# A change to a kernel

A Trainium2 kernel in Tile for eight cores. Each change is traced through the code before it is run; then its result is given, and at the end why.

## The inputs

From the reference program:

~~~python
D_MODEL = 1024
BATCH = 1
SEQ = 1024
DEPTH = 1
D_MIX = D_MODEL
DIFF_WIDTH = D_MIX // 2
DIFF_HEADS = 4
DIFF_QK_DIM = 64
DIFF_V_DIM = DIFF_WIDTH // DIFF_HEADS
NSA_WIDTH = D_MIX - DIFF_WIDTH
NSA_HEADS = 8
NSA_HEAD_DIM = NSA_WIDTH // NSA_HEADS
NSA_KV_HEADS = 2
NSA_GROUP = NSA_HEADS // NSA_KV_HEADS
CMP_BLOCK = 32
CMP_STRIDE = 16
CMP_HIDDEN = 256
SEL_BLOCK = 64
SEL_TOPK = 8
N_LOCAL_BLOCKS = 2
FORCE_BONUS = 1000.0
WINDOW = 512
Q_BLOCK = 128
SEL_Q_BLOCK = 32
RMS_EPS = 1e-6
NEG_BIG = -1e30
COL_DIFF_Q = DIFF_HEADS * 2 * DIFF_QK_DIM
COL_DIFF_K = DIFF_HEADS * 2 * DIFF_QK_DIM
COL_DIFF_V = DIFF_WIDTH
COL_DIFF_Z = DIFF_WIDTH
COL_NSA_Q = NSA_WIDTH
COL_NSA_KV = 6 * NSA_KV_HEADS * NSA_HEAD_DIM
COL_NSA_Z = NSA_WIDTH
COL_NSA_GATE = 3 * NSA_HEADS
IN_COLS = COL_DIFF_Q + COL_DIFF_K + COL_DIFF_V + COL_DIFF_Z + COL_NSA_Q + COL_NSA_KV + COL_NSA_Z + COL_NSA_GATE
kernel_name = 'hymba_diffattn_nsa_block'
_drawn_inputs = setup_float32
def setup_float32(seed: int = 0) -> dict:
    key = jax.random.key(0)
    ks = jax.random.split(key, 20)
    f32 = jnp.float32
    nrm = lambda k, shape, s: jax.random.normal(k, shape, f32) * s
    return {
        'x': nrm(ks[0], (BATCH, SEQ, D_MODEL), 1.0),
        'norm_g': 1.0 + nrm(ks[1], (DEPTH, D_MODEL), 0.02),
        'w_in': nrm(ks[2], (DEPTH, D_MODEL, IN_COLS), D_MODEL ** -0.5),
        'diff_q_norm_g': 1.0 + nrm(ks[3], (DEPTH, DIFF_QK_DIM), 0.02),
        'diff_k_norm_g': 1.0 + nrm(ks[4], (DEPTH, DIFF_QK_DIM), 0.02),
        'diff_lambda_q1': nrm(ks[5], (DEPTH, DIFF_QK_DIM), 0.1),
        'diff_lambda_k1': nrm(ks[6], (DEPTH, DIFF_QK_DIM), 0.1),
        'diff_lambda_q2': nrm(ks[7], (DEPTH, DIFF_QK_DIM), 0.1),
        'diff_lambda_k2': nrm(ks[8], (DEPTH, DIFF_QK_DIM), 0.1),
        'diff_subln_g': 1.0 + nrm(ks[9], (DEPTH, DIFF_V_DIM), 0.02),
        'nsa_q_norm_g': 1.0 + nrm(ks[10], (DEPTH, NSA_HEAD_DIM), 0.02),
        'nsa_k_norm_g': 1.0 + nrm(ks[11], (DEPTH, 3, NSA_HEAD_DIM), 0.02),
        'cmp_pos': nrm(ks[12], (DEPTH, 2, CMP_BLOCK, NSA_HEAD_DIM), 0.1),
        'cmp_w1': nrm(ks[13], (DEPTH, 2, CMP_BLOCK * NSA_HEAD_DIM, CMP_HIDDEN), (CMP_BLOCK * NSA_HEAD_DIM) ** -0.5),
        'cmp_b1': nrm(ks[14], (DEPTH, 2, CMP_HIDDEN), 0.01),
        'cmp_w2': nrm(ks[15], (DEPTH, 2, CMP_HIDDEN, NSA_HEAD_DIM), CMP_HIDDEN ** -0.5),
        'w_out': nrm(ks[16], (DEPTH, D_MIX, D_MODEL), D_MIX ** -0.5),
    }
def setup_float32(seed=0):
    import zlib
    import numpy as np
    out = dict(_drawn_inputs(seed))
    spreads = {}
    factors = {'norm_g': 3.926,
     'diff_q_norm_g': 7.458,
     'diff_k_norm_g': 8.0,
     'diff_lambda_q1': 200.0,
     'diff_lambda_q2': 2.972,
     'diff_lambda_k2': 4.558,
     'diff_subln_g': 23.568,
     'nsa_q_norm_g': 8.0,
     'nsa_k_norm_g': 8.0,
     'cmp_pos': 5.695,
     'cmp_b1': 36.641}
    for name, (base, spread) in spreads.items():
        noise = np.random.default_rng([zlib.crc32(name.encode()), seed]).standard_normal(out[name].shape)
        drawn = base * np.exp(spread * noise) if base else spread * noise
        out[name] = __import__('jax').numpy.asarray(drawn.astype(out[name].dtype))
    for name, factor in factors.items():
        out[name] = (out[name] * factor).astype(out[name].dtype)
    return out
def setup_inputs():
    return {k: jnp.asarray(v).astype(jnp.bfloat16) for k, v in setup_float32(0).items()}
~~~

## The kernel

This version passes the check below.

~~~python
import collections
import itertools
from contextlib import ExitStack
import numpy as np
import concourse.bass as bass
import concourse.tile as tile
from concourse import mybir
from concourse.kernels.custom_comms.operand import DstId, remote_transfer
from concourse.libnrt import PhysicalAddress, logical_to_physical_core_id
from concourse.replica_groups import get_dma_mask_from_physical
F16, BF16, F32 = mybir.dt.float16, mybir.dt.bfloat16, mybir.dt.float32
ACT = mybir.ActivationFunctionType
OP = mybir.AluOpType
AX = mybir.AxisListType
EPS = 1e-6
BIG = 32768.0
KA = 128
C_DQ, C_DK, C_DV, C_KSW, C_KCV, C_VSW, C_NQ, C_NZ, C_NG, C_DZ, C_END = (
    0, 256, 512, 768, 896, 1024, 1152, 1408, 1664, 1688, 1944)
T_ID, T_BIG, T_BD, T_C4, T_W4, T_CMP, T_END = 0, 128, 256, 384, 512, 640, 1144
M_W, M_C, M_D, M_END = 0, 128, 640, 1152
NEG = -1e30
def input_shard_spec():
    return {}
def _rows(b0, b1):
    while b0 < b1:
        n = min(b1 - b0, {0: 4, 1: 1, 2: 2, 3: 1}[b0 % 4])
        yield b0, b0 + n
        b0 += n
def _peer(arm, r):
    phys = logical_to_physical_core_id(arm.logical - arm.logical % 8 + r, arm.node_id_4)
    return PhysicalAddress.from_phys(phys, node_id=arm.node_id_4)
def _tables():
    i = np.arange(32)
    s16 = np.zeros((4, 128, T_END), np.float32)
    f32 = np.zeros((4, 128, 120), np.float32)
    msk = np.zeros((4, 128, M_END), np.float32)
    ktn = np.zeros((32, 1024), np.float32)
    posn = (4 * i[None, :] + np.arange(4)[:, None]).reshape(128)
    neg = lambda ok: np.where(ok, 0.0, -BIG)
    bd = np.zeros((128, 128)); bd[:64, :64] = 1; bd[64:, 64:] = 1
    tk = (128 * np.arange(8)[:, None] + posn[None, :]).reshape(1024)
    ktn[0:16] = 1000.0 * (tk[None, :] // 64 == np.arange(16)[:, None])
    ktn[16] = tk
    for j in range(4):
        qpos = 4 * i + j
        s16[j, :, T_ID:T_ID + 128] = np.eye(128)
        s16[j, :, T_BIG:T_BIG + 128] = BIG * np.eye(128)
        s16[j, :, T_BD:T_BD + 128] = bd
        s16[j, :, T_C4:T_C4 + 128] = np.tile(neg(posn[:, None] <= qpos[None, :]), (1, 4))
        s16[j, :, T_W4:T_W4 + 128] = np.tile(neg(posn[:, None] > qpos[None, :]), (1, 4))
        late = np.where(posn[None, :] <= qpos[:, None], 0.0, NEG)
        msk[j, :, M_W:M_W + 128] = np.tile(np.where(posn[None, :] > qpos[:, None], 0.0, NEG), (4, 1))
        msk[j, :, M_C + 384:M_C + 512] = np.tile(late, (4, 1))
        for b in range(4):
            msk[j, 32 * b:32 * b + 32, M_D + 128 * b:M_D + 128 * b + 128] = late
            msk[j, 32 * b:32 * b + 32, M_D + 128 * b + 128:] = NEG
        t = 128 * np.arange(8)[None, :] + qpos[:, None]
        ok = (16 * np.arange(63) + 31)[None, None, :] <= t[:, :, None]
        s16[j, :, T_CMP:T_CMP + 504] = np.broadcast_to(neg(ok)[None], (4, 32, 8, 63)).reshape(128, 504)
        f32[j, :, 0:32] = np.tile(np.eye(32), (4, 1))
        cs, ss = 16 * np.arange(63)[:, None], 64 * np.arange(16)[None, :]
        f32[j, :63, 32:48] = (cs < ss + 64) & (cs + 32 > ss)
        for T in range(2):
            tt = (128 * (4 * T + np.arange(4))[:, None] + qpos[None, :]).reshape(128)
            blk = tt // 64
            jb = np.arange(16)[None, :]
            valid = jb <= blk[:, None]
            forced = valid & ((jb == 0) | (jb >= blk[:, None] - 1))
            f32[j, :, 48 + 16 * T:64 + 16 * T] = valid
            f32[j, :, 80 + 16 * T:96 + 16 * T] = np.where(valid, 0.0, -1.0) + 1000.0 * forced
        f32[j, :, 112] = np.tile(qpos >= 31, 4)
    qn = np.zeros((2, 32, 8, 4, 32), np.float32)
    qd = np.zeros((2, 32, 4, 256), np.float32)
    for g in range(2):
        for h in range(4):
            qn[g, 16, :, h, :] = 2.0 ** -(4 * g + h + 1)
            qd[g, 16, h] = 2.0 ** (-2 * (2 * g + h // 2 + 1))
    h16 = np.float16
    pm = lambda a, dt: np.ascontiguousarray(a.transpose(1, 0, 2)).astype(dt)
    return (pm(s16, h16), pm(f32, np.float32), pm(msk, mybir.dt.np(BF16)), ktn.astype(h16),
            pm(qn.reshape(2, 32, 1024), h16), pm(qd.reshape(2, 32, 1024), h16))
def kernel(tc, ins, outs):
    nc = tc.nc
    t16, t32, tmk, tkn, tqn, tqd = [nc.inline_tensor(a, name=n) for a, n in zip(
        _tables(), ("ctab", "ftab", "mtab", "kntab", "qntab", "qdtab"))]
    x = ins["x"][0]
    w_in = ins["w_in"][0].rearrange("(dt p) c -> p dt c", p=128)
    w_out = ins["w_out"][0]
    out = outs[0][0]
    pid = nc.partition_id()
    jj = pid % 4
    gg = pid // 4
    MM = nc.tensor.matmul
    nc.scalar.preload_act_table_set("natural_log_exp_and_others")
    groups = [list(range(8))]
    with tc.sbuf_pool(name="cst", bufs=1) as cst, tc.sbuf_pool(name="wk", bufs=2) as wk, \
            ExitStack() as stk:
        ps = None
        def T(shape, dt, name):
            return cst.tile(shape, dt, name=name)
        def one_ps(dt=F32, name="one"):
            return ps.tile([128, 512 if dt == F32 else 1024], dt, name=name, tag="one")
        def sm_ps(dt=F32, name="sm"):
            return ps.tile([128, 512 if dt == F32 else 1024], dt, name=name, tag="one")
        def acc_ps(name="acc"):
            return ps.tile([128, 512], F32, name=name, tag="acc", bufs=3)
        sp, ac = nc.sync.dma_start, nc.scalar.dma_start
        ld = nc.gpsimd.dma_start
        xr = x.rearrange("(T q r) d -> q r T d", T=2, r=4)
        xb = T([128, 2, 1024], BF16, "xb")
        wt = cst.tile([128, 8, C_END], BF16, name="wt", tag="w")
        c16 = T([128, T_END], F16, "c16")
        c32 = T([128, 120], F32, "c32")
        cm16 = T([128, M_END], BF16, "cm16")
        pr = T([16, 128], BF16, "pr")
        pr2 = T([9, 128], BF16, "pr2")
        ac(c16[:, 0:T_C4], t16[:, 0, 0:T_C4])
        ac(pr[8:16, :], ins["norm_g"][0].rearrange("(t p) -> t p", p=128))
        posv = ins["cmp_pos"][0].rearrange("v (s r) d -> s r v d", r=4)
        ac(pr[0:8, :].rearrange("s (v d) -> s v d", v=2).unsqueeze(1), posv[:, bass.ds(jj, 1), :, :])
        for Th in range(2):
            sp(xb[:, Th:Th + 1, :], xr[:, bass.ds(jj, 1), Th, :])
        for k, ap in ((0, ins["diff_q_norm_g"][0:1]), (1, ins["diff_k_norm_g"][0:1]),
                      (2, ins["nsa_q_norm_g"][0:1]), (4, ins["nsa_k_norm_g"][0, 0:1])):
            for half in range(2):
                ld(pr2[k:k + 1, 64 * half:64 * half + 64], ap)
        ld(pr2[3:4, :].rearrange("o (v d) -> o v d", v=2), ins["nsa_k_norm_g"][0:1, 1:3])
        ld(pr2[5:9, :], ins["cmp_b1"][0].rearrange("v (h p) -> (v h) p", p=128))
        def wload(dst, n, off):
            sp(wt[:, :, dst:dst + n], w_in[:, :, bass.ds(off, n)])
        g64 = gg * 64
        wload(C_KCV, 64, 2560 + g64)
        wload(C_KCV + 64, 64, 2688 + g64)
        w1 = T([128, 8, 256], BF16, "w1")
        w1v = ins["cmp_w1"][0].rearrange("v (s r d) n -> v d r s n", s=8, r=4, d=64)
        for kv in range(2):
            sp(w1[64 * kv:64 * kv + 64].unsqueeze(1), w1v[kv][:, bass.ds(jj, 1), :, :])
        wload(C_KSW, 64, 2816 + g64)
        wload(C_KSW + 64, 64, 3072 + g64)
        wload(C_VSW, 64, 2944 + g64)
        wload(C_VSW + 64, 64, 3200 + g64)
        wload(C_DK, 256, 512 + gg * 256)
        wload(C_DV, 256, 1024 + gg * 256)
        wload(C_NQ, 256, 2048 + gg * 256)
        wload(C_DQ, 256, gg * 256)
        w2 = T([128, 2, 2, 64], BF16, "w2")
        kS, kW = T([128, 8, 4, 32], F16, "kS"), T([128, 8, 4, 32], F16, "kW")
        kD = T([128, 4, 8, 4, 32], F16, "kD")
        qS, qW = T([128, 8, 4, 32], F16, "qS"), T([128, 8, 4, 32], F16, "qW")
        qD = T([128, 4, 8, 32], F16, "qD")
        fl = lambda ap: ap.rearrange("p b h i -> p (b h i)")
        kSf, kWf = fl(kS[:]), fl(kW[:])
        kDf = kD[:].rearrange("p h b j i -> p h (b j i)")
        qDf = qD[:].rearrange("p h b i -> p h (b i)")
        sgb = T([128, 128], BF16, "sgb")
        lamv = T([128, 4, 64], BF16, "lamv")
        def late_loads(q):
            q(c16[:, T_C4:].unsqueeze(1), t16[:, bass.ds(jj, 1), T_C4:])
            q(cm16[:].unsqueeze(1), tmk[:, bass.ds(jj, 1), :])
            q(w2[:], ins["cmp_w2"][0].rearrange("v (h p) d -> p v h d", p=128))
            q(fl(qW[64:96]).unsqueeze(1), tqn[:, bass.ds(gg, 1), :])
            q(kWf[64:96, :], tkn[:, :])
            q(wt[:, :, C_NZ:C_NZ + 256], w_in[:, :, bass.ds(3328 + gg * 256, 256)])
            q(wt[:, :, C_NG:C_NG + 24], w_in[:, :, 3840:3864])
            for c in range(4):
                q(kDf[64:96, c, :], tkn[:, :])
            q(qD[64:96].rearrange("p h b i -> p (h b i)").unsqueeze(1), tqd[:, bass.ds(gg, 1), :])
            q(wt[:, :, C_DZ:C_DZ + 256], w_in[:, :, bass.ds(1536 + gg * 256, 256)])
            q(c32[:].unsqueeze(1), t32[:, bass.ds(jj, 1), :])
            q(fl(qS[64:96]).unsqueeze(1), tqn[:, bass.ds(gg, 1), :])
            q(kSf[64:96, :], tkn[:, :])
            q(sgb[:], ins["diff_subln_g"][0:1, :].to_broadcast([128, 128]))
            for k, n in enumerate(("diff_lambda_q1", "diff_lambda_k1", "diff_lambda_q2", "diff_lambda_k2")):
                q(lamv[:, k, :], ins[n][0:1, :].to_broadcast([128, 64]))
        epsb = T([128, 2], F32, "epsb")
        nc.vector.memset(epsb[:, 0:1], 64 * EPS)
        nc.vector.memset(epsb[:, 1:2], EPS)
        mC4, mW4 = c16[:, T_C4:T_C4 + 128], c16[:, T_W4:T_W4 + 128]
        mCmp = c16[:, T_CMP:T_CMP + 504]
        ident, bigI, bd64 = c16[:, T_ID:T_ID + 128], c16[:, T_BIG:T_BIG + 128], c16[:, T_BD:T_BD + 128]
        hs = T([128, 4, 64], F16, "hs")
        nc.gpsimd.memset(hs[:, :, 63:64], 0.0)
        e2v = T([128, 2, 2, 65], F16, "e2v")
        e3v = T([128, 2, 2, 129], F16, "e3v")
        nc.vector.memset(e2v[:, :, :, 64:65], 1.0)
        nc.vector.memset(e3v[:, :, :, 128:129], 1.0)
        nc.vector.memset(kDf[96:128, 0:2], 1.0)
        nc.gpsimd.memset(kWf[96:128, :], 1.0)
        nc.gpsimd.memset(fl(qW[96:128]), 0.0)
        nc.gpsimd.memset(kDf[96:128, 2], 1.0)
        nc.gpsimd.memset(kDf[96:128, 3], 1.0)
        nc.gpsimd.memset(qDf[96:128], 0.0)
        nc.gpsimd.memset(fl(qS[96:128]), 0.0)
        nc.gpsimd.memset(kSf[96:128, :], 1.0)
        EN = mybir.EngineType
        STT = nc.vector.scalar_tensor_tensor
        TT = nc.vector.tensor_tensor
        land1 = T([128, 4, 256], F16, "land1")
        land2 = T([128, 4, 256], F16, "land2")
        land3 = T([128, 4, 512], F16, "land3")
        vSW = T([128, 4, 2, 2, 65], F16, "vSW")
        vD = T([128, 4, 2, 2, 129], F16, "vD")
        recv = {n: T([128, w], F16, n) for n, w in (("r0", 512), ("rD1", 256), ("rN1", 256))}
        everys = [T([128, 8, 512], BF16, f"every{k}") for k in range(2)]
        cc = stk.enter_context(tc.collective(
            replica_groups=groups, sems=8,
            shared_outs=[t[:] for t in (land1, land2, land3, vSW, vD, *recv.values(), *everys)]))
        sems = iter(cc.sems)
        pre = ExitStack()
        ps = pre.enter_context(tc.psum_pool(name="pre", bufs=8))
        man = tc.manual_schedule(engines={EN.PE, EN.Activation, EN.DVE})
        man.__enter__()
        gvf = T([128, 16], F32, "gvf")
        gv2 = T([128, 12], F32, "gv2")
        gk = T([128, 4], F32, "gk")
        xT = T([128, 8, 2, 128], F16, "xT")
        ssq = T([128, 2], F32, "ssq")
        rx = T([128, 2], F32, "rx")
        tps = {}
        def xsq(b, dve=False):
            sq = wk.tile([128, 1024], F16, name="sq")
            if dve:
                nc.vector.tensor_tensor_reduce(sq[:], xb[:, b, :], xb[:, b, :], 1.0, 0.0, OP.mult, OP.add, ssq[:, b:b + 1])
            else:
                nc.scalar.activation(sq[:], xb[:, b, :], ACT.Square, accum_out=ssq[:, b:b + 1])
            nc.scalar.activation(rx[:, b:b + 1], ssq[:, b:b + 1], ACT.Ln, bias=epsb[:, 1:2], scale=1.0 / 1024)
            nc.scalar.activation(rx[:, b:b + 1], rx[:, b:b + 1], ACT.Exp, scale=-0.5)
        def xtp(b):
            xs = wk.tile([128, 1024], F16, name="xs")
            nc.vector.tensor_scalar(xs[:], xb[:, b, :], rx[:, b:b + 1], None, OP.mult)
            tp = tps[b] = one_ps(F16, "tp")
            for dt in range(8):
                nc.tensor.transpose(tp[:, dt * 128:dt * 128 + 128], xs[:, dt * 128:dt * 128 + 128], ident)
        def xev(b):
            TT(xT[:, :, b, :], tps[b][:].rearrange("p (t q) -> p t q", t=8),
               gvf[:, 8:16].unsqueeze(2).to_broadcast([128, 8, 128]), OP.mult)
        own = lambda dt: xT[:, dt].rearrange("p b q -> p (b q)")
        def proj(c0, n, rhs, pt=None, k0=0):
            pt = pt or one_ps()
            for k in range(k0, n // 256):
                for dt in range(8):
                    MM(pt[:, 256 * k:256 * k + 256], wt[:, dt, c0 + 128 * k:c0 + 128 * k + 128], rhs(dt), start=dt == 0, stop=dt == 7)
            return pt[:, :n]
        def vproj(c0, n):
            pt = one_ps()
            for t in range(2):
                for dt in range(8):
                    MM(pt[:, n * t:n * t + n], xT[:, dt, t, :], wt[:, dt, c0:c0 + n], start=dt == 0, stop=dt == 7)
            return pt[:, :2 * n]
        def square(pt, n):
            q2 = wk.tile([128, 512], BF16, name="q2")
            nc.scalar.activation(q2[:, :n], pt, ACT.Square)
            return q2
        def rstd(q2, n):
            s_ = one_ps(name="sp")
            MM(s_[:, :n], bd64, q2[:, :n], start=True, stop=True)
            rs = wk.tile([128, 512], F32, name="rs")
            nc.scalar.activation(rs[:, :n], s_[:, :n], ACT.Ln, bias=epsb[:, 0:1])
            nc.scalar.activation(rs[:, :n], rs[:, :n], ACT.Exp, scale=-0.5)
            return rs
        def sigmoid(e):
            nc.vector.tensor_scalar(e, e, 1e18, 1.0, OP.min, OP.add)
            nc.scalar.activation(e, e, ACT.Ln)
            nc.scalar.activation(e, e, ACT.Exp, scale=-1.0)
        def group_gather(land, mine, vland=None, vmine=None):
            sem = next(sems)
            for arm in tc.SwitchCoreId([EN.Pool], n=256):
                me = arm.logical % 8
                sends, vsends = [], []
                for k in range(4):
                    pa = _peer(arm, me - me % 4 + k)
                    reach = get_dma_mask_from_physical(arm.pa.phys, pa.phys)
                    engines = [e for e in range(16) if reach >> e & 1][4 * k:4 * k + 4]
                    to = [DstId(rid=pa.rid, pnc=pa.pnc)]
                    sends.append(remote_transfer(dst_ids=to, dma_engine_mask=sum(1 << e for e in engines),
                                                 remote_sem=sem.sem, src=mine, dst=land[:, me % 4, :]))
                    for b, e in enumerate(engines if vland is not None else ()):
                        r = 32 * (me % 4)
                        vsends.append(remote_transfer(
                            dst_ids=to, dma_engine_mask=1 << e, remote_sem=sem.sem,
                            src=vmine[32 * b:32 * b + 32].rearrange("p t h d -> p (t h d)"),
                            dst=vland[r:r + 32, b].rearrange("p t h d -> p (t h d)")))
                cc.remote_dma_fused(sends)
                if vsends:
                    cc.remote_dma_fused(vsends)
            if vland is None:
                cc.wait_inc(sem, 16, acquire=[land[:]])
            else:
                cc.wait_inc(sem, 32, acquire=[land[:], vland[:]])
        def gather_first(land, mine):
            sem = next(sems)
            for arm in tc.SwitchCoreId([EN.Pool], n=256):
                me = arm.logical % 8
                total = sum(bin(get_dma_mask_from_physical(_peer(arm, k).phys, _peer(arm, 0).phys)).count("1")
                            for k in range(8))
                pa = _peer(arm, 0)
                cc.remote_dma_fused([remote_transfer(
                    dst_ids=[DstId(rid=pa.rid, pnc=pa.pnc)],
                    dma_engine_mask=get_dma_mask_from_physical(arm.pa.phys, pa.phys),
                    remote_sem=sem.sem, src=mine, dst=land[:, me, :])])
                if me == 0:
                    cc.wait_inc(sem, total, acquire=[land[:]])
        xsq(0)
        xsq(1, True)
        warm = one_ps(name="warm")
        def warm_up(n):
            for _ in range(n):
                MM(warm[:, 0:384], ident, c16[:, 0:384], start=True, stop=True)
        warm_up(10)
        xtp(0)
        prp = one_ps(name="prp")
        MM(prp[:, 0:16], pr[:, :], ident[0:16, 0:16], start=True, stop=True)
        nc.vector.tensor_copy(gvf[:], prp[:, 0:16])
        warm_up(4)
        xtp(1)
        xev(0)
        TT(xT[:, 4:8, 1, :], tps[1][:, 512:1024].rearrange("p (t q) -> p t q", t=4),
           gvf[:, 12:16].unsqueeze(2).to_broadcast([128, 4, 128]), OP.mult)
        for dt in range(4):
            nc.scalar.activation(xT[:, dt, 1, :], tps[1][:, 128 * dt:128 * dt + 128], ACT.Copy, scale=gvf[:, 8 + dt:9 + dt])
        kvA, kvB = T([128, 256], F16, "kvA"), T([128, 256], F16, "kvB")
        warm_up(6)
        pt = proj(C_KCV, 256, own)
        for k, dst in enumerate((kvA, kvB)):
            TT(dst[:].rearrange("p (m s) -> p m s", s=4), pt.rearrange("p (m s) -> p m s", s=4),
               gvf[:, 4 * k:4 * k + 4].unsqueeze(1).to_broadcast([128, 64, 4]), OP.add)
        pk = proj(C_KSW, 256, own)
        q2k = square(pk, 256)
        hp_ = [one_ps(name="hps%d" % kv) for kv in range(2)]
        for ht in range(2):
            for s in range(8):
                src = kvA if s < 4 else kvB
                for kv in range(2):
                    sl = slice(64 * kv, 64 * kv + 64)
                    MM(hp_[kv][:, 64 * ht:64 * ht + 63], w1[sl, s, 128 * ht:128 * ht + 128],
                       src[sl, :].rearrange("p (m s) -> p s m", s=4)[:, s % 4, s // 4:s // 4 + 63],
                       start=s == 0, stop=s == 7)
        for kv in range(2):
            nc.vector.tensor_copy(hs[:, 2 * kv:2 * kv + 2, 0:63],
                                  hp_[kv][:, 0:128].rearrange("p (k m) -> p k m", k=2)[:, :, 0:63])
        group_gather(land1, hs[:].rearrange("p k m -> p (k m)"))
        pv = vproj(C_VSW, 128)
        prp = one_ps(name="prp")
        MM(prp[:, 0:9], pr2[:, :], ident[0:9, 0:9], start=True, stop=True)
        nc.vector.tensor_copy(gv2[:, 0:9], prp[:, 0:9])
        nc.vector.tensor_scalar(gk[:], gv2[:, 1:5], 8.0, None, OP.mult)
        e2k = T([128, 256], F16, "e2k")
        rsk = rstd(q2k, 256)
        STT(e2k[:], pk, gk[:, 2:3], rsk[:, :256], OP.mult, OP.mult)
        nc.vector.memset(c16[0:1, T_C4:T_C4 + 2], 0.0)
        nc.scalar.copy(e2v[:, :, :, 0:64], pv.rearrange("p (t h d) -> p t h d", t=2, h=2))
        group_gather(land2, e2k[:], vSW, e2v)
        late_loads(sp)
        pdk = proj(C_DK, 512, own)
        q2d = square(pdk, 512)
        pdv = vproj(C_DV, 256)
        e3k = T([128, 512], F16, "e3k")
        rsd = rstd(q2d, 512)
        STT(e3k[:], pdk, gk[:, 0:1], rsd[:], OP.mult, OP.mult)
        nc.scalar.copy(e3v[:, :, :, 0:128], pdv.rearrange("p (t h d) -> p t h d", t=2, h=2))
        group_gather(land3, e3k[:], vD, e3v)
        pnq = proj(C_NQ, 512, own)
        q2n = square(pnq, 512)
        hq = one_ps(name="hq")
        for j in range(4):
            MM(hq[:, 0:256], ident, land1[:, j, :], start=j == 0, stop=j == 3)
        u = T([128, 2, 256], F32, "u")
        TT(u[:, 0, :].rearrange("p (k m) -> p k m", k=4), hq[:, 0:256].rearrange("p (k m) -> p k m", k=4),
           gv2[:, 5:9].unsqueeze(2).to_broadcast([128, 4, 64]), OP.add)
        nc.scalar.activation(u[:, 1, :], u[:, 0, :], ACT.Exp, scale=-1.0)
        pdq_ = one_ps()
        proj(C_DQ, 256, own, pdq_)
        l2 = lambda sl: land2[sl].rearrange("p j (b i) -> p b j i", b=8)
        sigmoid(u[:, 1, :])
        rsn = rstd(q2n, 512)
        pdq = proj(C_DQ, 512, own, pdq_, 1)
        hT = T([128, 2, 2, 64], F16, "hT")
        TT(hT[:].rearrange("p a b m -> p (a b m)"), u[:, 0, :], u[:, 1, :], OP.mult)
        nc.vector.tensor_copy(kW[0:64], l2(slice(64, 128)))
        for h in range(4):
            sl, c0 = slice(64 * (h % 2), 64 * (h % 2) + 64), 256 * (h // 2)
            v = lambda a: a.rearrange("p (b i) -> p b i", i=32)
            STT(qS[0:64, :, h, :], v(pnq[sl, c0:c0 + 256]), gv2[sl, 2:3], v(rsn[sl, c0:c0 + 256]), OP.mult, OP.mult)
        q2q = square(pdq, 512)
        nc.vector.tensor_copy(qW[0:64], qS[0:64])
        later = collections.deque()
        zD = T([128, 2, 256], F32, "zD")
        zN = T([128, 2, 256], F32, "zN")
        gN = T([128, 2, 3, 4], F32, "gN")
        zst = {}
        def zproj(key, c0, n, t):
            pt = one_ps(name="zps")
            for dt in range(8):
                MM(pt[:, :n], xT[:, dt, t, :], wt[:, dt, c0:c0 + n], start=dt == 0, stop=dt == 7)
            th = wk.tile([128, 280], F32, name="th", bufs=4)
            zc = wk.tile([128, 256], F32, name="zc", bufs=4)
            nc.scalar.activation(th[:, :n], pt[:, :n], ACT.Exp, scale=-1.0)
            nc.scalar.copy(zc[:], pt[:, 0:256])
            zst[key] = zc, th
            return lambda: sigmoid(th[:, :n])
        def zfin_n(Th):
            zc, th = zst["n", Th]
            nc.gpsimd.tensor_tensor(zN[:, Th, :], th[:, 0:256], zc[:], OP.mult)
            nc.gpsimd.tensor_copy(gN[:, Th].unsqueeze(2),
                                  th[:, 256:280].rearrange("p (c g h) -> p c g h", c=3, g=2)[:, :, bass.ds(gg, 1), :])
        def zfin_d(Th):
            zc, th = zst["d", Th]
            zd = zD[:, Th, :].rearrange("p (h d) -> p h d", h=2)
            nc.gpsimd.tensor_tensor(zD[:, Th, :], th[:, 0:256], zc[:], OP.mult)
            nc.gpsimd.tensor_tensor(zd, zd, sgf[:].unsqueeze(1).to_broadcast([128, 2, 128]), OP.mult)
        def row_max(dst, lq, kf, tiles):
            for k, (o, e, m) in enumerate(tiles):
                n = 128 * (e - o)
                S = one_ps(name="S")
                MM(S[:, 0:n], lq, kf[0:KA, 128 * o:128 * e], start=True, stop=True)
                d = dst[:, k:k + 1]
                if m is None:
                    nc.vector.tensor_reduce(d, S[:, 0:n], AX.X, OP.max)
                else:
                    scr = wk.tile([128, 512], BF16, name="scr")
                    nc.vector.tensor_tensor_reduce(scr[:, 0:n], S[:, 0:n], cm16[:, m:m + n], 1.0, -3e38, OP.add, OP.max, d)
                yield
        nms = {n: T([128, 8, 2], F16, "nm" + n) for n in "wsd"}
        def max_row(name, Th, put):
            nm = nms[name][:, 4 * Th:4 * Th + 4]
            if Th:
                TT(nm[:, :, 0:1], nm[:, :, 0:1], nm[:, :, 1:2], OP.max)
            yield
            mr = one_ps(name="mr")
            for k in range(4):
                MM(mr[96:97, 128 * k:128 * k + 128], nm[:, k, 0:1], ident, start=True, stop=True)
            yield
            put(mr[96:97, :])
            yield
        def nsa_max(kf, qt, win, name, Th):
            for b in range(4 * Th, 4 * Th + 4):
                if b < 4:
                    tiles = [(0, b + 1, M_C + 384 - 128 * b)]
                elif win:
                    tiles = [(b - 4, b, M_W), (b, b + 1, M_C + 384)]
                else:
                    tiles = [(0, 4, None), (4, b + 1, M_C + 384 - 128 * (b - 4))]
                yield from row_max(nms[name][:, b], qt[0:KA, b].rearrange("p h i -> p (h i)"), kf, tiles)
            yield from max_row(name, Th, lambda r: nc.scalar.mul(
                qt[96:97, 4 * Th:4 * Th + 4].rearrange("p b h i -> p (b h i)"), r, -1.0))
        def diff_max(Th):
            for c in range(4):
                yield from row_max(nms["d"][:, 4 * Th + c], qDf[0:KA, c, 128 * Th:128 * Th + 128], kDf[:, c],
                                   [(0, 4, None), (4, 8, M_D)] if Th else [(0, 4, M_D)])
            yield from max_row("d", Th, lambda r: nc.scalar.mul(
                qDf[96:97, :, 128 * Th:128 * Th + 128], r.rearrange("p (h q) -> p h q", h=4), -1.0))
        def run(g):
            for _ in g:
                pass
        def flush():
            while later:
                later.popleft()()
        def weave(a, b, n=1):
            a, b = iter(a), iter(b)
            live = True
            while live:
                live = False
                for g, k in ((a, n), (b, 1)):
                    for _ in range(k):
                        if later:
                            later.popleft()()
                        if next(g, g) is not g:
                            live = True
        sg0 = zproj(("n", 0), C_NZ, 280, 0)
        kcp = one_ps(name="kcp")
        for ht in range(2):
            MM(kcp[0:64, 0:63], w2[:, 0, ht, :], hT[:, 0, ht, 0:63], start=ht == 0, stop=ht == 1)
        for ht in range(2):
            MM(kcp[0:63, 64:128], hT[:, 1, ht, 0:63], w2[:, 1, ht, :], start=ht == 0, stop=ht == 1)
        k2 = wk.tile([64, 64], BF16, name="k2")
        nc.scalar.activation(k2[:, 0:63], kcp[0:64, 0:63], ACT.Square)
        sg1 = zproj(("n", 1), C_NZ, 280, 1)
        sg0()
        ksp = one_ps(name="ksp")
        MM(ksp[0:64, 0:63], bd64[0:64, 0:64], k2[:, 0:63], start=True, stop=True)
        krs = wk.tile([64, 64], F32, name="krs")
        nc.scalar.activation(krs[:, 0:63], ksp[0:64, 0:63], ACT.Ln, bias=epsb[0:64, 0:1])
        nc.scalar.activation(krs[:, 0:63], krs[:, 0:63], ACT.Exp, scale=-0.5)
        kc = T([64, 64], F16, "kc")
        STT(kc[:, 0:63], kcp[0:64, 0:63], gk[0:64, 3:4], krs[:, 0:63], OP.mult, OP.mult)
        vc = T([64, 64], F16, "vc")
        nc.vector.tensor_copy(vc[0:63, :], kcp[0:63, 64:128])
        rsq = rstd(q2q, 512)
        w0 = nsa_max(kWf, qW, True, "w", 0)
        for _ in range(4):
            next(w0)
        for hd in range(2):
            for c in range(2):
                kcopy = nc.gpsimd.tensor_copy(
                    kD[0:64, 2 * hd + c], land3[64 * c:64 * c + 64, :, 256 * hd:256 * hd + 256].rearrange(
                        "p j (b i) -> p b j i", b=8))
        with tc.issue_after(kcopy.ins):
            nc.gpsimd.tensor_copy(kS[0:64], l2(slice(0, 64)))
        pc16 = T([128, 8, 63], F16, "pc16")
        sc = one_ps(name="sc")
        MM(sc[:, 0:504], bigI, mCmp, start=True, stop=True)
        for b in range(8):
            MM(sc[:, 63 * b:63 * b + 63], qS[0:64, b].rearrange("p h i -> p (h i)"), kc[:, 0:63],
               start=False, stop=True, skip_group_check=True)
        sc3 = sc[:, 0:504].rearrange("p (b c) -> p b c", b=8)
        sgd0 = zproj(("d", 0), C_DZ, 256, 0)
        cm = T([128, 8], F32, "cm")
        nc.vector.tensor_reduce(cm[:], sc3, AX.X, OP.max)
        pc = T([128, 8, 63], F32, "pc")
        TT(pc[:], sc3, cm[:].unsqueeze(2).to_broadcast([128, 8, 63]), OP.subtract)
        nc.scalar.activation(pc[:], pc[:], ACT.Exp)
        run(w0)
        for hd in range(2):
            for c in range(2):
                sl = slice(64 * c, 64 * c + 64)
                cs_ = slice(256 * hd, 256 * hd + 256)
                STT(qDf[0:64, 2 * hd + c], pdq[sl, cs_], gv2[sl, 0:1], rsq[sl, cs_], OP.mult, OP.mult)
        cs = T([128, 8], F32, "cs")
        nc.vector.tensor_reduce(cs[:], pc[:], AX.X, OP.add)
        nc.vector.reciprocal(cs[:], cs[:])
        TT(cs[:, 0:1], cs[:, 0:1], c32[:, 112:113], OP.mult)
        TT(pc[:], pc[:], cs[:].unsqueeze(2).to_broadcast([128, 8, 63]), OP.mult)
        nc.gpsimd.tensor_copy(pc16[:], pc[:])
        sg1()
        sgd1 = zproj(("d", 1), C_DZ, 256, 1)
        d0 = diff_max(0)
        for _ in range(4):
            next(d0)
        sgd0()
        run(d0)
        sgd1()
        pre.close()
        ps = stk.enter_context(tc.psum_pool(name="ps", bufs=5))
        woT = cst.tile([128, 8, C_END], BF16, name="woT", tag="w")
        sp(woT[:, :, 0:1024], w_out.rearrange("(k p) n -> p k n", p=128))
        xres = T([128, 2, 512], BF16, "xres")
        for Th in range(2):
            for nh in range(2):
                sp(xres[64 * nh:64 * nh + 64, Th, :], x[bass.ds(pid * 64 + 512 * Th, 64), 512 * nh:512 * nh + 512])
        ims = T([64, 256], F32, "ims")
        score = T([128, 2, 16], F32, "score")
        top = T([128, 2, 8], F32, "top")
        rep = T([128, 2, 16], F32, "rep")
        selb = T([128, 2, 16], F16, "selb")
        def selection():
            im = sm_ps(name="im")
            for b in range(8):
                MM(im[0:63, 32 * b:32 * b + 32], pc[:, b, :], c32[:, 0:32], start=True, stop=True)
            nc.vector.tensor_copy(ims[0:63, :], im[0:63, 0:256])
            yield
            ip = sm_ps(name="ip")
            for Th in range(2):
                MM(ip[:, 16 * Th:16 * Th + 16], ims[0:63, 128 * Th:128 * Th + 128], c32[0:63, 32:48], start=True, stop=True)
            fs = lambda t: t[:].rearrange("p t s -> p (t s)")
            TT(fs(score), ip[:, 0:32], c32[:, 48:80], OP.mult)
            TT(fs(score), fs(score), c32[:, 80:112], OP.add)
            for Th in range(2):
                nc.vector.max(top[:, Th, :], score[:, Th, :])
                nc.vector.match_replace(rep[:, Th, :], top[:, Th, :], score[:, Th, :], -5.0e4)
            nc.vector.tensor_scalar(fs(selb), fs(rep), -4.0e4, -30000.0, OP.is_gt, OP.mult)
            yield
            sp_ = sm_ps(F16, "selT")
            for Th in range(2):
                nc.tensor.transpose(sp_[0:16, 128 * Th:128 * Th + 128], selb[:, Th, :], ident)
            nc.vector.tensor_copy(
                qS[64:80], sp_[0:16, 0:256].rearrange("p (b i) -> p b i", i=32).unsqueeze(2).to_broadcast([16, 8, 4, 32]))
            yield
        lp = T([128, 2, 64], F32, "lp")
        TT(lp[:], lamv[:, 0::2, :], lamv[:, 1::2, :], OP.mult)
        sgf = T([128, 128], F32, "sgf")
        nc.vector.tensor_scalar(sgf[:], sgb[:], 0.8, None, OP.mult)
        ls = T([128, 4], F32, "ls")
        lam = T([128, 1], F32, "lam")
        def lambda_():
            nc.vector.tensor_reduce(ls[:, 0:2], lp[:], AX.X, OP.add)
            nc.scalar.activation(ls[:, 2:4], ls[:, 0:2], ACT.Exp)
            STT(lam[:], ls[:, 2:3], 0.8 - 0.6, ls[:, 3:4], OP.add, OP.subtract)
        onsa = T([128, 2, 256], F32, "onsa")
        pcT = T([64, 4, 8, 32], F16, "pcT")
        def o_cmp():
            tp = sm_ps(F16, "tp")
            for b in range(8):
                nc.tensor.transpose(tp[0:63, 128 * b:128 * b + 128], pc16[:, b, :], ident)
            nc.scalar.copy(pcT[0:63].rearrange("p h b i -> p b h i"), tp[0:63, :].rearrange("p (b h i) -> p b h i", b=8, h=4))
            yield
            pt = sm_ps(name="oc")
            for Th in range(2):
                for h in range(4):
                    MM(pt[:, 256 * Th + 64 * h:256 * Th + 64 * h + 64],
                       pcT[0:63, h, 4 * Th:4 * Th + 4, :].rearrange("p b i -> p (b i)"), vc[0:63, :], start=True, stop=True)
            def gate():
                for Th in range(2):
                    TT(onsa[:, Th, :].rearrange("p (h d) -> p h d", h=4),
                       pt[:, 256 * Th:256 * Th + 256].rearrange("p (h d) -> p h d", h=4),
                       gN[:, Th, 0, :].unsqueeze(2).to_broadcast([128, 4, 64]), OP.mult)
            later.append(gate)
            yield
        def pack(items):
            tiles, used, cur = [], 0, []
            for key, n in items:
                if used + n > 512:
                    tiles.append((used, cur))
                    used, cur = 0, []
                cur.append((key, used))
                used += n
            tiles.append((used, cur))
            return tiles
        def attend(Th, win, score, mix):
            items = []
            for kb in range(4 * Th + 4):
                lo, hi = max(kb, 4 * Th), min(kb + 5 if win else 8, 4 * Th + 4)
                items.append(((kb, lo, hi), (hi - lo) * 128))
            pend = []
            for used, its in pack(items):
                S = sm_ps(name="ST")
                P = wk.tile([128, 512], F16, name="P", bufs=6)
                first = True
                for (kb, lo, hi), off in its:
                    sv = S[:, off:off + (hi - lo) * 128].rearrange("p (h b i) -> p h b i", h=4, i=32)
                    for blk, m in ((kb, mC4), (kb + 4 if win else -1, mW4)):
                        if lo <= blk < hi:
                            MM(sv[:, :, blk - lo, :], bigI, m.rearrange("p (h i) -> p h i", h=4), start=first, stop=True,
                               skip_group_check=True)
                            first = False
                    score(sv, kb, lo, hi, first)
                    first = False
                nc.scalar.activation(P[:, 0:used], S[:, 0:used], ACT.Exp)
                pend.append((P, its))
                if len(pend) > 2:
                    P, its = pend.pop(0)
                    for (kb, lo, hi), off in its:
                        mix(P, off, kb, lo, hi)
                yield
            for P, its in pend:
                for (kb, lo, hi), off in its:
                    mix(P, off, kb, lo, hi)
                yield
        def nsa_out(kf, qt, br, win, name, Th, done):
            acc = acc_ps("o" + name)
            def score(sv, kb, lo, hi, first):
                MM(sv, kf[0:KA, 128 * kb:128 * kb + 128], qt[0:KA, lo:hi].rearrange("p b h i -> p h b i"),
                   start=first, stop=True, skip_group_check=True)
            def mix(P, off, kb, lo, hi):
                new = kb + 4 if win and kb > 0 else 99
                for l0, l1, st in ((lo, min(hi, new), kb == 0), (max(new, lo), hi, True)):
                    for m0, m1 in _rows(l0, l1):
                        for h in range(4):
                            c0 = off + 32 * ((hi - lo) * h + m0 - lo)
                            MM(acc[32 * (m0 - 4 * Th):32 * (m1 - 4 * Th), 65 * h:65 * h + 65],
                               P[:, c0:c0 + 32 * (m1 - m0)], vSW[:, kb % 4, kb // 4, br, :],
                               start=st and h == 0, stop=True, skip_group_check=True)
            yield from attend(Th, win, score, mix)
            later.append(lambda: done(acc))
        def combine(acc, Th):
            a = acc[:, 0:260].rearrange("p (h d) -> p h d", h=4)
            li = wk.tile([128, 4], F32, name="li")
            nc.vector.reciprocal(li[:].unsqueeze(2), a[:, :, 64:65])
            nc.vector.tensor_tensor(li[:], li[:], gN[:, Th, 2, :], OP.mult)
            tmp = wk.tile([128, 4, 64], F32, name="tmp")
            nc.vector.tensor_tensor(tmp[:], a[:, :, 0:64], li[:].unsqueeze(2).to_broadcast([128, 4, 64]), OP.mult)
            o = onsa[:, Th, :].rearrange("p (h d) -> p h d", h=4)
            TT(o, o, tmp[:], OP.add)
            nc.gpsimd.tensor_tensor(onsa[:, Th, :], onsa[:, Th, :], zN[:, Th, :], OP.mult)
        def finish(acc, Th, dst):
            a = acc[:, 0:260].rearrange("p (h d) -> p h d", h=4)
            li = wk.tile([128, 4], F32, name="li")
            nc.vector.reciprocal(li[:].unsqueeze(2), a[:, :, 64:65])
            tmp = wk.tile([128, 4, 64], F32, name="tmp")
            TT(tmp[:], a[:, :, 0:64], zN[:, Th, :].rearrange("p (h d) -> p h d", h=4), OP.mult)
            TT(li[:], li[:], gN[:, Th, 1, :], OP.mult)
            for h in range(4):
                STT(dst[:, 64 * h:64 * h + 64], tmp[:, h, :], li[:, h:h + 1], onsa[:, Th, 64 * h:64 * h + 64], OP.mult, OP.add)
        def diff_out(Th, od_out, done):
            accs = [acc_ps("oD%d" % hd) for hd in range(2)]
            def score(sv, kb, lo, hi, first):
                for c in range(4):
                    MM(sv[:, c], kDf[0:KA, c, 128 * kb:128 * kb + 128], qD[0:KA, c, lo:hi],
                       start=first and c == 0, stop=True, skip_group_check=True)
            def mix(P, off, kb, lo, hi):
                for hc in range(4):
                    hd, c = divmod(hc, 2)
                    for m0, m1 in _rows(lo, hi):
                        c0 = off + 32 * ((hi - lo) * hc + m0 - lo)
                        MM(accs[hd][32 * (m0 - 4 * Th):32 * (m1 - 4 * Th), 129 * c:129 * c + 129],
                           P[:, c0:c0 + 32 * (m1 - m0)], vD[:, kb % 4, kb // 4, hd, :],
                           start=kb == 0 and c == 0, stop=True, skip_group_check=True)
            yield from attend(Th, False, score, mix)
            a = [t[:, 0:258].rearrange("p (c d) -> p c d", c=2) for t in accs]
            li = wk.tile([128, 2, 2], F32, name="liD")
            od = wk.tile([128, 2, 128], F32, name="od")
            so = wk.tile([128, 4], F32, name="so")
            t1 = wk.tile([128, 2, 128], F32, name="t1")
            def inverse():
                for hd in range(2):
                    nc.vector.reciprocal(li[:, hd, :].unsqueeze(2), a[hd][:, :, 128:129])
                nc.vector.tensor_scalar(li[:, :, 1], li[:, :, 1], lam[:], None, OP.mult)
                for r in range(2):
                    nc.scalar.activation(t1[:, r, :], a[r][:, 1, 0:128], ACT.Copy, scale=li[:, r, 1:2])
            def difference():
                for r in range(2):
                    STT(od[:, r, :], a[r][:, 0, 0:128], li[:, r, 0:1], t1[:, r, :], OP.mult, OP.subtract)
                    t2 = wk.tile([128, 128], F32, name="t2")
                    nc.scalar.activation(t2[:], od[:, r, :], ACT.Square, accum_out=so[:, r:r + 1])
                nc.scalar.activation(so[:, 2:4], so[:, 0:2], ACT.Ln, bias=epsb[:, 1:2], scale=1.0 / 128)
                nc.scalar.activation(so[:, 2:4], so[:, 2:4], ACT.Exp, scale=-0.5)
            def norm():
                for r in range(2):
                    STT(od_out[:, 128 * r:128 * r + 128], od[:, r, :], so[:, 2 + r:3 + r],
                        zD[:, Th, 128 * r:128 * r + 128], OP.mult, OP.mult)
                done()
            later.extend((inverse, difference, norm))
        def exchange(src, name):
            r_ = recv[name]
            sem = next(sems)
            inc = cc.remote_dma_broadcast_einops(r_[:], src, remote_sem=sem, rearrange="R (S a) f -> S (R a) f")
            cc.wait_inc(sem, inc, acquire=[r_[:]])
        ov = out.rearrange("(t r q) d -> t q r d", t=2, r=8)
        o0 = T([128, 512], F16, "o0")
        oD1, oN1 = T([128, 256], F16, "oD1"), T([128, 256], F16, "oN1")
        pos = {}
        def out_part(Th, r, k0):
            if Th not in pos:
                pos[Th] = acc_ps("po")
            oT = wk.tile([128, 4, 16, 4], F16, name="oT", bufs=4)
            tp = sm_ps(F16, "tpo")
            for f in range(2):
                nc.tensor.transpose(tp[:, 128 * f:128 * f + 128], r[:, 128 * f:128 * f + 128], ident)
            for f, copy in enumerate((nc.vector.tensor_copy, nc.scalar.copy)):
                copy(oT[:, f::2].rearrange("p k a j -> p k j a"),
                                      tp[:, 128 * f:128 * f + 128].rearrange("p (g j a) -> p g j a", g=2, j=4))
            yield
            for k in range(4):
                for nh in range(2):
                    MM(pos[Th][64 * nh:64 * nh + 64, 0:512], oT[:, k].rearrange("p a j -> p (a j)"),
                       woT[:, k0 + k, 512 * nh:512 * nh + 512], start=k0 + k == 0, stop=True, skip_group_check=True)
                if k % 2:
                    yield
        def write(Th):
            res = T([128, 512], BF16, f"res{Th}")
            TT(res[:], pos[Th][:], xres[:, Th, :], OP.add)
            every = everys[Th]
            gather_first(every, res[:])
            with tc.If(pid == 0):
                for nh in range(2):
                    nc.sync.dma_start(ov[Th][:, :, 512 * nh:512 * nh + 512], every[64 * nh:64 * nh + 64])
        def fin_s0(acc):
            finish(acc, 0, o0[:, 256:512])
            exchange(o0[:], "r0")
        def fin_s1(acc):
            finish(acc, 1, oN1)
            exchange(oN1[:], "rN1")
        def out0():
            yield from out_part(0, recv["r0"][:, 0:256], 0)
            yield from out_part(0, recv["r0"][:, 256:512], 4)
            write(0)
            yield from out_part(1, recv["rD1"][:], 0)
        chain = itertools.chain
        lambda_()
        for Th in range(2):
            zfin_n(Th)
        for Th in range(2):
            zfin_d(Th)
        sel = selection()
        def step(g):
            next(g)
            yield
        done_max = set()
        def maxes(key, g):
            yield from g
            done_max.add(key)
        oc, w1m = o_cmp(), nsa_max(kWf, qW, True, "w", 1)
        side = chain(step(sel), step(oc), step(w1m), step(oc), step(w1m), step(sel), step(w1m), step(w1m), step(sel),
                     maxes("w1", w1m), maxes("s0", nsa_max(kSf, qS, False, "s", 0)), maxes("d1", diff_max(1)),
                     maxes("s1", nsa_max(kSf, qS, False, "s", 1)))
        def after(key, make):
            while key and key not in done_max:
                next(side)
            yield from make()
        main = chain(
            nsa_out(kWf, qW, 1, True, "w", 0, lambda a: combine(a, 0)),
            diff_out(0, o0, lambda: None),
            after("w1", lambda: nsa_out(kWf, qW, 1, True, "w", 1, lambda a: combine(a, 1))),
            after("s0", lambda: nsa_out(kSf, qS, 0, False, "s", 0, fin_s0)),
            after("d1", lambda: diff_out(1, oD1, lambda: exchange(oD1[:], "rD1"))))
        credit = 0.0
        for _ in main:
            if later:
                later.popleft()()
            credit += 1.35
            while credit >= 1:
                credit -= 1
                next(side, None)
        run(after("s1", lambda: iter(())))
        weave(nsa_out(kSf, qS, 0, False, "s", 1, fin_s1), out0())
        flush()
        run(out_part(1, recv["rN1"][:], 4))
        write(1)
        man.__exit__(None, None, None)
~~~

## The check

Each version is built for the chip and then run in the instruction-level simulator with its race detector on. The run must end, and the outputs must be finite and agree with the reference within bounds. A version can fail by a data race, a semaphore race, a deadlock, NaN or inf, wrong values, a read of memory that it has not written, or a refusal by the build. The simulator fills memory that was never written with NaN and refuses most reads of bytes that still belong to an earlier tile. Tile gives a tile its slot at its first write; tiles of one tag take their slots in the order in which the code first writes them, while other ready work may be reordered; a deadlock over slots is found when the kernel is built. The race detector takes semaphore waits and drains, with what follows from them, as order. Queue order serves between TensorE's matmuls and transposes, except in the row-tile case below; on another engine it does not order a compute instruction's write after an earlier compute instruction's read, whatever the distance. It also counts as data races, when nothing orders them, two engines on one PSUM bank and 32-partition quadrant, reads included; two matmuls from different row tiles of one tiling mode into one bank and quadrant; and two Pool instructions in which different Q7 cores both read or both write the same 16 partitions, the cores being counted from each operand's start partition. A wait on an engine's compute instruction covers its earlier compute instructions. Most reads of SBUF or PSUM bytes last written under another tensor's name are refused, padding included.

## Change 1, to the kernel above

~~~diff
--- before.py
+++ after.py
@@ -492,7 +492,7 @@
             next(w0)
         for hd in range(2):
             for c in range(2):
-                kcopy = nc.gpsimd.tensor_copy(
+                kcopy = (nc.gpsimd.tensor_copy if hd else nc.scalar.copy)(
                     kD[0:64, 2 * hd + c], land3[64 * c:64 * c + 64, :, 256 * hd:256 * hd + 256].rearrange(
                         "p j (b i) -> p b j i", b=8))
         with tc.issue_after(kcopy.ins):
@@ -506,29 +506,19 @@
         sc3 = sc[:, 0:504].rearrange("p (b c) -> p b c", b=8)
         sgd0 = zproj(("d", 0), C_DZ, 256, 0)
         cm = T([128, 8], F32, "cm")
-        nc.vector.tensor_reduce(cm[:], sc3, AX.X, OP.max)
-        pc = T([128, 8, 63], F32, "pc")
-        TT(pc[:], sc3, cm[:].unsqueeze(2).to_broadcast([128, 8, 63]), OP.subtract)
-        nc.scalar.activation(pc[:], pc[:], ACT.Exp)
+        nc.vector.tensor_reduce(cm[:], sc3, AX.X, OP.max, negate=True)
+        pc, cs = T([128, 8, 63], F32, "pc"), T([128, 8], F32, "cs")
+        for b in range(8):
+            nc.scalar.activation(pc[:, b, :], sc3[:, b, :], ACT.Exp, bias=cm[:, b:b + 1], accum_out=cs[:, b:b + 1])
+        sgd1 = zproj(("d", 1), C_DZ, 256, 1)
         run(w0)
         for hd in range(2):
             for c in range(2):
                 sl = slice(64 * c, 64 * c + 64)
                 cs_ = slice(256 * hd, 256 * hd + 256)
                 STT(qDf[0:64, 2 * hd + c], pdq[sl, cs_], gv2[sl, 0:1], rsq[sl, cs_], OP.mult, OP.mult)
-        cs = T([128, 8], F32, "cs")
-        nc.vector.tensor_reduce(cs[:], pc[:], AX.X, OP.add)
-        nc.vector.reciprocal(cs[:], cs[:])
-        TT(cs[:, 0:1], cs[:, 0:1], c32[:, 112:113], OP.mult)
-        TT(pc[:], pc[:], cs[:].unsqueeze(2).to_broadcast([128, 8, 63]), OP.mult)
-        nc.gpsimd.tensor_copy(pc16[:], pc[:])
         sg1()
-        sgd1 = zproj(("d", 1), C_DZ, 256, 1)
-        d0 = diff_max(0)
-        for _ in range(4):
-            next(d0)
         sgd0()
-        run(d0)
         sgd1()
         pre.close()
         ps = stk.enter_context(tc.psum_pool(name="ps", bufs=5))
@@ -544,6 +534,11 @@
         rep = T([128, 2, 16], F32, "rep")
         selb = T([128, 2, 16], F16, "selb")
         def selection():
+            nc.vector.reciprocal(cs[:], cs[:])
+            TT(cs[:, 0:1], cs[:, 0:1], c32[:, 112:113], OP.mult)
+            nc.gpsimd.tensor_tensor(pc[:], pc[:], cs[:].unsqueeze(2).to_broadcast([128, 8, 63]), OP.mult)
+            nc.gpsimd.tensor_copy(pc16[:], pc[:])
+            yield
             im = sm_ps(name="im")
             for b in range(8):
                 MM(im[0:63, 32 * b:32 * b + 32], pc[:, b, :], c32[:, 0:32], start=True, stop=True)
@@ -567,9 +562,9 @@
                 qS[64:80], sp_[0:16, 0:256].rearrange("p (b i) -> p b i", i=32).unsqueeze(2).to_broadcast([16, 8, 4, 32]))
             yield
         lp = T([128, 2, 64], F32, "lp")
-        TT(lp[:], lamv[:, 0::2, :], lamv[:, 1::2, :], OP.mult)
+        nc.gpsimd.tensor_tensor(lp[:], lamv[:, 0::2, :], lamv[:, 1::2, :], OP.mult)
         sgf = T([128, 128], F32, "sgf")
-        nc.vector.tensor_scalar(sgf[:], sgb[:], 0.8, None, OP.mult)
+        nc.gpsimd.tensor_scalar(sgf[:], sgb[:], 0.8, None, OP.mult)
         ls = T([128, 4], F32, "ls")
         lam = T([128, 1], F32, "lam")
         def lambda_():
@@ -578,6 +573,7 @@
             STT(lam[:], ls[:, 2:3], 0.8 - 0.6, ls[:, 3:4], OP.add, OP.subtract)
         onsa = T([128, 2, 256], F32, "onsa")
         pcT = T([64, 4, 8, 32], F16, "pcT")
+        gated = []
         def o_cmp():
             tp = sm_ps(F16, "tp")
             for b in range(8):
@@ -590,6 +586,7 @@
                     MM(pt[:, 256 * Th + 64 * h:256 * Th + 64 * h + 64],
                        pcT[0:63, h, 4 * Th:4 * Th + 4, :].rearrange("p b i -> p (b i)"), vc[0:63, :], start=True, stop=True)
             def gate():
+                gated.append(True)
                 for Th in range(2):
                     TT(onsa[:, Th, :].rearrange("p (h d) -> p h d", h=4),
                        pt[:, 256 * Th:256 * Th + 256].rearrange("p (h d) -> p h d", h=4),
@@ -653,6 +650,9 @@
             yield from attend(Th, win, score, mix)
             later.append(lambda: done(acc))
         def combine(acc, Th):
+            if not gated:
+                later.append(lambda: combine(acc, Th))
+                return
             a = acc[:, 0:260].rearrange("p (h d) -> p h d", h=4)
             li = wk.tile([128, 4], F32, name="li")
             nc.vector.reciprocal(li[:].unsqueeze(2), a[:, :, 64:65])
@@ -756,7 +756,6 @@
             write(0)
             yield from out_part(1, recv["rD1"][:], 0)
         chain = itertools.chain
-        lambda_()
         for Th in range(2):
             zfin_n(Th)
         for Th in range(2):
@@ -765,12 +764,16 @@
         def step(g):
             next(g)
             yield
+        def ln():
+            lambda_()
+            yield
         done_max = set()
         def maxes(key, g):
             yield from g
             done_max.add(key)
-        oc, w1m = o_cmp(), nsa_max(kWf, qW, True, "w", 1)
-        side = chain(step(sel), step(oc), step(w1m), step(oc), step(w1m), step(sel), step(w1m), step(w1m), step(sel),
+        oc, d0, w1m = o_cmp(), diff_max(0), nsa_max(kWf, qW, True, "w", 1)
+        side = chain(step(d0), step(sel), step(d0), step(d0), step(sel), step(d0), step(oc), step(d0), step(oc), step(sel), maxes("d0", d0),
+                     step(w1m), step(w1m), step(sel), step(w1m), step(w1m), step(ln()),
                      maxes("w1", w1m), maxes("s0", nsa_max(kSf, qS, False, "s", 0)), maxes("d1", diff_max(1)),
                      maxes("s1", nsa_max(kSf, qS, False, "s", 1)))
         def after(key, make):
@@ -779,7 +782,7 @@
             yield from make()
         main = chain(
             nsa_out(kWf, qW, 1, True, "w", 0, lambda a: combine(a, 0)),
-            diff_out(0, o0, lambda: None),
+            after("d0", lambda: diff_out(0, o0, lambda: None)),
             after("w1", lambda: nsa_out(kWf, qW, 1, True, "w", 1, lambda a: combine(a, 1))),
             after("s0", lambda: nsa_out(kSf, qS, 0, False, "s", 0, fin_s0)),
             after("d1", lambda: diff_out(1, oD1, lambda: exchange(oD1[:], "rD1"))))
~~~

### Trace

1. Hunks in order.
- kD fill: for hd=0 the copies land3→kD[0:64, 0..1] move from GpSimd to ScalarE; hd=1 stays. `kcopy` feeds `tc.issue_after`.
- Compressed softmax: `cm` becomes a negated max. Eight Exp activations read `sc3[:, b, :]` with bias `cm`, writing `pc` and `cs`. `sgd1` is earlier, and d0 leaves the "pre" PSUM pool.
- `selection()` gains a first stage: reciprocal, c32 factor, GpSimd product on `pc`, `pc16`.
- `lp` and `sgf` move from VectorE to GpSimd.
- `gated` list; `combine` defers itself.
- `lambda_` becomes a side step; the side order changes; `diff_out(0)` sits behind `after("d0")`.

2. kD copies. Are the operands legal on ScalarE? Both are SBUF F16. The output is `kD[0:64, 0 or 1]`, [64,8,4,32], and the input is a rearranged land3 view at start partition 0 or 64. Dim 0 steps one row in each, so the partition rule for access patterns is kept. ScalarE now needs land3's arrival, given by `cc.wait_inc(sem, 32, acquire=[land[:], vland[:]])`. PE reads land1 and VectorE reads land2 through the same kind of acquire, so tracking covers a reader off Pool.

3. Can ScalarE, in fixed order, block something land3 needs? The send needs `e3k` (VectorE) and `e3v` (`nc.scalar.copy(e3v...)`), both earlier in code on every core. No cycle. The last `kcopy` has hd=1, c=1, so `kcopy.ins` is still a Pool instruction, and the kS copy still follows it on Pool.

4. Softmax numbers. Before: exp(s − max). Now ACTIVATE gives exp(1·s + cm) with cm = −max in fp32: the same quantity. `accum_out=cs[:, b:b+1]` must overwrite, not add to unwritten bytes; `xsq` uses `accum_out=ssq[:, b:b+1]` on a `ssq` never cleared, and the Trainium skill describes the accumulator output as the sum of the fp32 results along the free dim. All eight columns are written, b=0..7. Fully masked rows give a finite positive sum, then `c32[:, 112:113]` zeroes them, as before.

5. Does ScalarE reading `sc`'s bank collide with VectorE or PE there? The bias `cm` comes from VectorE's reduce of the whole of `sc3`, so the first Exp waits for that reduce, which itself follows the matmuls. Only ScalarE touches the bank afterwards. `sgd1`'s zproj takes another slot of the eight, and only pdq and sc are held across steps there. Its `th`/`zc` tiles are the fourth of `bufs=4`, as in the old count.

6. Selection stage one. `cs` is written by ScalarE, then in place by VectorE; Tile has both accesses by tile. The GpSimd product has SBUF operands only, all starting at partition 0 over 128 partitions, so each Q7 core keeps its own 16; `pc16` reads them with the same cores. `im` (PE, fp32 `pc`) and `o_cmp` (PE, `pc16`) must be emitted after this stage. That rests on the side order.

7. Side order: d0, sel1, d0, d0, sel2, d0, oc1, d0, oc2, sel3, maxes(d0), w1m, w1m, sel4, w1m, w1m, ln, maxes(w1)... `step` calls `next(g)`, and an exhausted generator would raise. Yields: selection 4, used 4; o_cmp 2, used 2; diff_max(0) 4+3=7, five stepped and the rest in `maxes`; w1m at least 7 and four stepped; `ln` one. None runs out. sel1 precedes sel2 and oc1.

8. Main by hand. nsa_out w0 packs 512, 384, 256+128: three tiles, five yields (two drains). Credit 5×1.35 = 6.75, so six side steps: d0, sel1, d0, d0, sel2, d0. Then w0 ends and `later` = [combine0]. `after("d0")` next runs oc1, d0, oc2 (gate appended: [combine0, gate]), sel3, mr, put, and finally marks d0 done while taking the first w1m step. Only then does diff_out(0) read row 96 of qD, so the negated max is in place.

9. Does combine0 read `onsa` before gate writes it? First pop: `gated` is empty, combine0 goes to the back. Second pop: gate. Third: combine0. diff_out(0) also has five yields, so combine0 is emitted before w1's acc is first written. Acc slots: ow plus two oD fill 3; w1 then takes ow's slot, released by combine0. Closed by `later.append(lambda: combine(acc, Th))` and that count.

10. Tag "one", 5 slots, while oc's `pt` waits for gate. Written after pt and before gate: ip, mr, S(w1m 1), ST, S(w1m 2), selT: six tiles. A fixed ring of five would block PE on pt. Slots come from a free pool, though. The printed code shows the same: `pdq_` is held across sp, zps, kcp, zps, ksp, sp, four S and sc, more than eight tiles, in a pool of eight. Here ip, S, ST, selT are each consumed in their own step, and mr by its `put` one step on. At most pt, mr and one current tile are live, under five, and all freeing instructions precede on their queues. No deadlock.

11. `lam`. diff_out(0) appends `inverse` to `later` at its end. By then credit 0.75 + 5×1.35 = 7.5 gives seven side steps after w1m's first: w1m, sel4, w1m, w1m, ln and two more. `lambda_` is emitted before `inverse` is popped. `lp` is written by Pool earlier in the text.

12. `lp`, `sgf` on GpSimd: bf16 SBUF inputs, fp32 outputs, an immediate 0.8, all 128 partitions from 0. The Trainium skill bars GpSimd from PSUM and counts one-input elementwise work as ordinary there. `zfin_d` reads `sgf` later on Pool with the same core split, and Tile places the dependency. lamv and sgb come from `late_loads(sp)`, queued before woT's load, so Pool's wait on them meets no cycle.

13. Remaining. d0 in the "ps" pool: `one_ps` reads the rebound `ps`, so its tiles come from the open pool. nm "d" columns 0..3 are written before `mr`. sel4 writes qS[64:80] before nsa_max s0 reads it, and w1 uses qW only. No semaphore, collective order or SBUF size changes; `cs` and `pc` are the same tiles declared earlier. `negate=True` is a builder argument whose definition is not printed; its name fits the use.

14. Weighing. No ordering, slot or value fault followed. The riskiest new access is combine0's read of `onsa` against a gate that now comes later, closed by `if not gated`; next is pt held under tag "one", closed by at most three live tiles in five slots. The forecast is that the version passes, with small doubt over the unseen `negate` argument and GpSimd `tensor_scalar`.

Verdict before the run: it passes the check (chance of passing: 86 in 100).

### Result

The version passed the check.

## Why change 1 passed

A near version read memory that it had not written, or went out of bounds:

~~~text
concourse.bass_interp.WorkerFailure: Worker process crashed during simulation: 1 (exit code 1), 2 (exit code 1), 3 (exit code 1), 4 (exit code 1), 7 (exit code 1), 8 (exit code 1)
Worker 1 raised RuntimeError: Attempt to read data for sbuf tensor onsa_1923 (id: 98) accessed memory that's uninitialized
(The other workers' errors are in this exception's `raised`, and on stderr.)
~~~

From that version to this one:

~~~diff
--- before.py
+++ after.py
@@ -574,4 +574,5 @@
         onsa = T([128, 2, 256], F32, "onsa")
         pcT = T([64, 4, 8, 32], F16, "pcT")
+        gated = []
         def o_cmp():
             tp = sm_ps(F16, "tp")
@@ -586,4 +587,5 @@
                        pcT[0:63, h, 4 * Th:4 * Th + 4, :].rearrange("p b i -> p (b i)"), vc[0:63, :], start=True, stop=True)
             def gate():
+                gated.append(True)
                 for Th in range(2):
                     TT(onsa[:, Th, :].rearrange("p (h d) -> p h d", h=4),
@@ -649,4 +651,7 @@
             later.append(lambda: done(acc))
         def combine(acc, Th):
+            if not gated:
+                later.append(lambda: combine(acc, Th))
+                return
             a = acc[:, 0:260].rearrange("p (h d) -> p h d", h=4)
             li = wk.tile([128, 4], F32, name="li")
~~~

The place most likely to break is `combine`'s use of `onsa`: `TT(o, o, tmp[:], OP.add)` needs the bytes that `gate` writes. `nsa_out` for the first window half ends after 5 yields and 6 side steps (d0, sel, d0, d0, sel, d0), and then does `later.append(lambda: done(acc))`. Only afterwards does `after("d0", ...)` drive the two `step(oc)` calls, the second of which appends `gate`. So `later` holds combine, then gate.

`main`'s loop pops one entry per yield. The first pop finds `gated` empty, so `later.append(lambda: combine(acc, Th))` puts combine behind gate. The second pop runs gate, which sets `gated` and writes both halves of `onsa`; the third runs combine.

The near version lacks exactly these lines, so its first pop reads `onsa` before any write. Its message names it: "sbuf tensor onsa_1923 ... uninitialized". Tile orders accesses in the order in which the code emits them, so no semaphore could have repaired that.

The rule comes from the code (first-in, first-out `later`) and the message. The deferral is safe for slots too: combine is emitted on the third of `diff_out`'s five yields, before the second window `nsa_out` needs the accumulator slot back (3 buffers: one window, two diff).

The trace in hindsight. The forecast was right. Step 9 decided it: it ran the pops combine, gate, combine and quoted the re-append line; steps 7 and 8 supply its counts, and recounting gives the same 5 yields, 6 side steps and seven d0 yields.

Step 10 is false in its count: "selT: six tiles". Before gate is popped, `diff_out` has already yielded a second time, so a second ST is written too: ip, mr, S, ST, S, selT, ST, seven. The conclusion survives, since each is consumed promptly.

The pass settles, for the simulator only, the doubts over `negate=True` in step 13 and over `tensor_scalar` on GpSimd; step 13 rested on a guess from the argument's name. The chip was not run.

To carry over. When a change reorders generators that feed a queue of deferred closures, replay the queue pop by pop and check that the closure that first writes a buffer is emitted before the one that reads it.
